# A change to a kernel

A Trainium2 kernel in raw Bass. Each change is traced through the code before it is run; then its result is given, and at the end why.

## The inputs

From the reference program:

~~~python
D_MODEL = 1024
BATCH = 1
SEQ = 512
DEPTH = 2
N_MIXERS = 2
N_CONV = (DEPTH + 1) // 2
N_ATTN = DEPTH // 2
CONV_WIDTH = 31
N_HEADS = 8
HEAD_DIM = D_MODEL // (2 * N_HEADS)
V_DIM = 2 * HEAD_DIM
Q_BLOCK = 128
NUM_BUCKETS = 32
MAX_EXACT = NUM_BUCKETS // 2
MAX_DISTANCE = 128
D_FF = int(math.ceil(8 * D_MODEL / 3 / 256) * 256)
PLE_DIM = 256
EPS = 1e-6
CHUNK = 64
A_HEADS = 8
A_HEAD_DIM = 64
A_WIDTH = A_HEADS * A_HEAD_DIM
IDX_HEADS = 8
IDX_DIM = 64
TOPK_MAX = 256
B_WIDTH = 512
B_GROUPS = 8
SHORT_CONV = 3
C_WIDTH = 512
POOL_WINDOWS = (2, 4, 8, 16)
C_GROUPS = len(POOL_WINDOWS)
C_GROUP_DIM = C_WIDTH // C_GROUPS
D_HEADS = 8
D_NOPE = 64
D_ROPE = 32
D_V = 64
Q_LORA = 384
KV_LORA = 256
ROPE_BASE = 10000.0
D_FF_2 = 2816
FFN_CONV = 3
LN_EPS = 1e-5
RMS_EPS = 1e-6
DN_ALPHA = (2 * DEPTH) ** 0.25
DN_BETA = (8 * DEPTH) ** -0.25
NEG = -1e30
EVEN_IN = sum(EVEN_SIZES)
EVEN_OUT = A_WIDTH + B_WIDTH
ODD_SIZES = (C_WIDTH, Q_LORA, KV_LORA, D_ROPE)
N_ODD = DEPTH // 2
def setup_inputs(seed=0):
    out = dict(first_inputs(seed))
    for name, value in second_inputs(seed + 1).items():
        if name != "x":
            out[name + "_2"] = value
    return out
def setup_inputs(seed=0):
    import zlib
    import numpy as np
    out = dict(_drawn_inputs(seed))
    spreads = {}
    factors = {'attn_lambda_k2': 2.992,
     'ple_norm_g': 3.713,
     'ada_b_2': 3.18,
     'ln_mix_g_2': 3.728,
     'ln_mix_b_2': 3.979,
     'ln_ffn_g_2': 3.982,
     'ln_ffn_b_2': 4.013,
     'q_norm_g_2': 8.0,
     'w_uq_2': 4.317,
     'kv_norm_g_2': 8.0}
    for name, (base, spread) in spreads.items():
        noise = np.random.default_rng([zlib.crc32(name.encode()), seed]).standard_normal(out[name].shape)
        drawn = base * np.exp(spread * noise) if base else spread * noise
        out[name] = __import__('jax').numpy.asarray(drawn.astype(out[name].dtype))
    for name, factor in factors.items():
        out[name] = (out[name] * factor).astype(out[name].dtype)
    return out
~~~

## The kernel

This version passes the check below. Parts that the changes do not touch are left out, as marked.

~~~python
import math
from contextlib import ExitStack
import concourse.bass as bass
import numpy as np
from concourse import mybir
F32 = mybir.dt.float32
F32R = mybir.dt.float32r
ALU = mybir.AluOpType
ACT = mybir.ActivationFunctionType
AX = mybir.AxisListType
P = 128
S = 512
D = 1024
DC = D // P
# ... lines 15 to 31 left out
QK_DIM = NOPE + ROPE
# ... lines 33 to 69 left out
    def stage(name, slots, tiles_of_slot, transfers=1):
# ... lines 71 to 118 left out
class Step:
    def __init__(self, first, counter=None, unroll=0):
        self.first, self.counter, self.unroll = first, counter, unroll
    def at(self, f):
        if self.counter is None:
            return f(self.first)
        return f(self.first) + self.counter * (f(self.first + self.unroll) - f(self.first))
def run_steps(engine, n, body, unroll=4, peel=0, tail=0):
    for j in range(min(peel, n)):
        body(Step(j))
    turns = (n - peel - tail) // unroll
    if turns > 1:
        with engine.Fori(0, turns) as i:
            for s in range(unroll):
                body(Step(peel + s, i, unroll))
    else:
        turns = 0
    for j in range(peel + turns * unroll, n):
        body(Step(j))
# ... lines 138 to 140 left out
    def next(self, sem, n=1):
        self.seen[sem.name] = self.seen.get(sem.name, 0) + n
        return self.seen[sem.name]
    def take(self, sem, n):
        return self.next(sem, n) - n
class Chain:
    def __init__(self, engine, sem):
        self.engine, self.sem = engine, sem
        self.base = self.local = 0
        self.per, self.step_base = 0, 0
    def begin(self, per):
        self.base += self.local
        self.local, self.per = 0, per
# ... lines 154 to 161 left out
    def __call__(self, instruction, open_=0):
# ... lines 163 to 165 left out
def build(nc, a, out):
    stages, landed_due, tiles_after, split_no, slot_width, hi_free = plan_slots()
    n_slots = len(slot_width)
    with ExitStack() as ctx:
# ... lines 170 to 176 left out
        def sem(name):
            return ctx.enter_context(nc.semaphore(name))
# ... lines 179 to 193 left out
        norm_gain, norm_shift = sb("norm_gain", 3 * DC), sb("norm_shift", 3 * DC)
        ps = ctx.enter_context(nc.psum_tensor("ps", [P, 8, S], F32))
        bias_rows = nc.dram_tensor("bias_rows", [HEADS, 640], F32).ap()
        def chunk(t, c, n=1):
            return t[:, c * S:(c + n) * S]
# ... lines 199 to 215 left out
        ident, flip, ones, ones64 = const("ident"), const("flip"), const("ones"), const("ones64")
        key_fold, chunkmask, ahead = const("key_fold"), const("chunkmask"), const("ahead")
        eps_rms, eps_ln = con[:, CONST_AT["eps"]:CONST_AT["eps"] + 1], con[:, CONST_AT["eps"] + 1:CONST_AT["eps"] + 2]
        sq = [chunk(tmp, 0), chunk(tmp, 1)]
        sum1, sum2 = chunk(tmp, 2), chunk(tmp, 3)
        rinv = [chunk(tmp, 4), chunk(tmp, 5)]
# ... lines 222 to 225 left out
        conv_out = arena[:, 0:DC * S]
# ... lines 227 to 263 left out
        def tap_diag(c, t):
            at = pe_base[c] + t
            src, at = (diag_early, at) if c < 5 else (diag_late, at - early_taps)
# ... lines 267 to 281 left out
        index_raw = rinv[0]
# ... lines 283 to 291 left out
        qkv_root, value_root = sum2, small[:, 8:12]
# ... lines 293 to 307 left out
        stat_done = sem("stat_done")
        half_chain = sem("half_chain")
        x_free = sem("x_free")
        mean_done = sem("mean_done")
# ... lines 312 to 317 stand in the diff
        index_copied, index_turned = sem("index_copied"), sem("index_turned")
        lat_ready = sem("lat_ready")
        key_turned = sem("key_turned")
        key_folded = sem("key_folded")
# ... lines 322 to 336 left out
        pe_taps_done = sem("pe_taps_done")
# ... lines 338 to 348 left out
        d_chain, a_chain = sem("d_chain"), sem("a_chain")
# ... lines 350 to 389 left out
        def _(sp):
# ... lines 391 to 396 left out
            def load(name, sources, unroll=4, only=None):
                k0, slots, _ = stages[name]
                def body(st):
# ... lines 400 to 402 left out
                    for dst, src in sources(st, raw[s]):
                        sp.dma_start(dst, src).then_inc(landed[s], 16)
# ... lines 405 to 491 left out
            sp.wait_ge(tile_done, stages["e_out"][2] + 1)
# ... lines 493 to 505 left out
        def _(pe):
# ... lines 507 to 535 left out
            def stage_gemm(name, x=(xu, xu), kc=(DC, DC), wait=True, behind=None, order=range(DC), stat=None, drain=False):
                t0 = stages[name][2]
                cols = plain_cols if name in PLAIN else pair_cols
                last = stages[name][1] - 1
# ... lines 540 to 554 left out
                def body(st):
# ... lines 556 to 583 left out
                rest(name, body, last - 1 if drain else last)
                if drain:
                    drained()
            def rest(name, body, count):
                turns = count // 4
                if turns > 1:
                    with pe.Fori(0, turns) as i:
                        for s in range(4):
                            body(Step(1 + s, i, 4))
                else:
                    turns = 0
                for j in range(1 + 4 * turns, 1 + count):
                    body(Step(j))
            def stage_down(name):
                t0 = stages[name][2]
                x0 = n.take(x_ready, HC)
                def body(st):
# ... lines 601 to 608 left out
                run_steps(pe, DC, body, 4)
            def rms_stat(adds=9):
                n.take(squared, DC)
                pe.wait_ge(summed, n.next(summed, adds))
                pe.matmul(ps[:, 4], ones, sum2, start=True, stop=True).then_inc(stat_done, 1)
            def ln_stat(last_chunk, chunk_made, chunks=()):
                n.take(summed, DC - 1)
                for c, x in enumerate(chunks):
                    pe.wait_ge(h_ready, c + 1)
                    pe.matmul(ps[:, 4], ones, x, start=c == 0, stop=False)
# ... lines 619 to 628 stand in the diff
                ln_stat(chunk(h, DC - 1), lambda: pe.wait_ge(tile_used, BANKS + stages[name][2] + DC))
            def mod_vector():
                pe.wait_ge(ada_summed, n.next(ada_summed))
                rows = ada_rows.rearrange("p (c q) -> p c q", q=4)
# ... lines 633 to 635 left out
            def values(name):
                t0 = stages[name][2]
                def body(st):
# ... lines 639 to 647 left out
                run_steps(pe, stages[name][1], body, 4)
            def attention(kind, behind_first=None):
# ... lines 650 to 652 left out
                def score_tiles(g):
                    nonlocal item
                    for comp in range(C):
                        for b in range(NB):
# ... lines 657 to 659 left out
                            elif item >= 4:
# ... lines 661 to 709 left out
            def qkv_attention():
# ... lines 711 to 714 left out
                m0, c0 = n.take(mixed, 4 * G), n.take(o_copied, G)
# ... lines 716 to 769 left out
                def weigh(g):
# ... lines 771 to 773 left out
                    if g > 0:
                        pe.wait_ge(o_copied, c0 + g)
# ... lines 776 to 785 left out
                def stat(g):
# ... lines 787 to 789 left out
                    pe.matmul(ps[:, stat_bank(g)], ones, chunk(act, 8 + g), start=True, stop=True).then_inc(stat_done, 1)
# ... lines 791 to 858 left out
            pe.matmul(ps[:, 3, 0:2], ones[0:64, :], lam[0:64, 0:2], start=True, stop=True).then_inc(bias_mm, 1)
# ... lines 860 to 872 left out
            ln_stat(chunk(conv_out, DC - 1), lambda: pe.wait_ge(h_ready, DC), [chunk(conv_out, c) for c in range(DC - 1)])
# ... lines 874 to 926 left out
            def gate_behind_scores():
                gate_slot(1)
                pe.wait_ge(tile_used, stages["e_out"][2] + BANKS)
# ... lines 930 to 936 left out
            def lat_stats(chunks):
                for i in chunks:
                    pe.wait_ge(squared, n.next(squared))
                    pe.matmul(ps[:, 4 if i < 3 else 5], ones, sq[i % 2], start=i in (0, 3), stop=i in (2, 4)).then_inc(stat_done, 1)
# ... lines 941 to 971 left out
            def pool_products():
# ... lines 973 to 978 left out
                pe.wait_ge(tile_used, stages["o_out"][2] + BANKS)
# ... lines 980 to 988 left out
        def _(dve):
# ... lines 990 to 1001 left out
            def sums_add(c, base):
# ... lines 1003 to 1007 left out
                else:
                    dve.tensor_tensor(sum2 if c == DC - 1 else square_sum_bank, square_sum_bank, sq[c % 2], ALU.add).then_inc(summed, 1)
            def low(t, hi, lo, count):
                dve.wait_ge(hi_done, count)
                dve.tensor_tensor(lo, t, hi.bitcast(F32), ALU.subtract).then_inc(x_ready, 1)
            def low_u(c, count, t=None):
                low(sq[c % 2] if t is None else t, chunk(u_hi, c), chunk(u_lo, c), count)
            def rms_apply(gain, gain_at):
                full = [ps[:, 6], ps[:, 7]]
# ... lines 1017 to 1019 left out
                for c in range(DC + 1):
                    if c < DC:
                        if c >= 2:
                            dve.wait_ge(x_ready, x0 + c - 1)
                        dve.scalar_tensor_tensor(full[c % 2], chunk(h, c), pcol(gain, gain_at + c), ps[:, 5],
                                                 ALU.mult, ALU.mult).then_inc(t_ready, 1)
# ... lines 1026 to 1053 stand in the diff
                    operand_low(DC - 1)
            def mixer_gains():
                for i, (name, at, sh) in enumerate((("ln_mix", 0, 24), ("ln_ffn", 0, 48), ("ln_mix", DC, 72))):
                    cut_ = slice(i * DC, (i + 1) * DC)
                    col = lambda s: par[:, PARAM_AT[f"{name}_{s}"] + at:PARAM_AT[f"{name}_{s}"] + at + DC]
                    scale_cols, shift_cols = mod[:, sh + 8:sh + 16], mod[:, sh:sh + 8]
                    link(dve.tensor_tensor(norm_gain[:, cut_], col("g"), scale_cols, ALU.mult))
                    link(dve.tensor_tensor(norm_shift[:, cut_], col("b"), scale_cols, ALU.mult))
                    link(dve.tensor_tensor(norm_shift[:, cut_], norm_shift[:, cut_], shift_cols, ALU.add))
                dve.sem_inc(gains_ready, 1)
            def residual(name, bias=None, gate=None, first=True, sums=True, scaled=False, gain=None, between=None):
                t0 = stages[name][2]
                ln = gate is not None
                base = sums_begin() if sums and not ln else None
                if ln and sums:
# ... lines 1069 to 1071 left out
                if ln and first and name != "e_out":
                    dve.wait_ge(h_new, n.next(h_new, DC))
                link.begin(1 if (ln and first) or scaled else 0)
                def body(st):
                    if not (ln and sums):
# ... lines 1077 to 1079 left out
                    if ln:
                        g = mod[:, gate + st.first:gate + st.first + 1] if st.counter is None else \
                            mod[:, bass.ds(st.at(lambda j: gate + j), 1)]
                        if first:
                            t = act_tmp[st.first % 2]
                            link(dve.tensor_scalar(t, bank, g, None, ALU.mult))
                            dve.scalar_tensor_tensor(hc, hc, DN_ALPHA, t, ALU.mult, ALU.add).then_inc(tile_used, 1)
                        else:
                            dve.scalar_tensor_tensor(hc, bank, g, hc, ALU.mult, ALU.add).then_inc(tile_used, 1)
                        if sums:
                            dve.wait_ge(tile_used, st.at(lambda j: BANKS + t0 + j + 1))
                    elif bias is not None:
                        dve.scalar_tensor_tensor(hc, bank, pcol_at(bias, st, lambda j: j), hc,
                                                 ALU.add, ALU.add).then_inc(tile_used, 1)
                    elif scaled:
                        link(dve.tensor_tensor(bank, bank, rinv[0], ALU.mult))
                        dve.tensor_tensor(hc, bank, hc, ALU.add).then_inc(tile_used, 1)
                    else:
                        dve.tensor_tensor(hc, bank, hc, ALU.add).then_inc(tile_used, 1)
# ... lines 1099 to 1102 left out
                def sums_in_psum(c, hc):
                    for k, src in ((0, hc), (1, sq[c % 2])):
# ... lines 1105 to 1114 left out
                        if c == DC - 2:
                            dve.sem_inc(sums_ready, 1)
                if gain:
                    i0, _ = n.take(hi_done, DC), n.take(x_ready, DC)
                    def operand_low(c):
                        dve.wait_ge(hi_done, i0 + c + 1)
                        dve.scalar_tensor_tensor(chunk(u_lo, c), chunk(h, c), pcol(gain[0], gain[1] + c), chunk(u_hi, c).bitcast(F32),
                                                 ALU.mult, ALU.subtract).then_inc(x_ready, 1)
# ... lines 1123 to 1149 left out
            def ada_step(layer, st, jj):
# ... lines 1151 to 1161 left out
                if s == 3:
# ... lines 1163 to 1169 left out
                    dve.tensor_reduce(rows, ada_turned.rearrange("p (b n) -> p b n", n=TURN), AX.X, ALU.add).then_inc(ada_fold, 1)
            def up_stage(i, part):
# ... lines 1172 to 1177 left out
                def body(st):
                    ada_link.step(st)
                    bank = read_tile(st, lambda j: t0 + 2 * j)
                    dve.tensor_tensor(act_tmp[st.first % 2], bank, rinv[0], ALU.mult).then_inc(gate_scaled, 1)
# ... lines 1182 to 1196 left out
            def up_conv_stage(i, layer, part):
# ... lines 1198 to 1201 left out
                def body(st):
# ... lines 1203 to 1216 left out
                    dve.tensor_tensor(sq[par_], act_tmp[par_], rinv[par_], ALU.mult).then_inc(t_ready, 1)
# ... lines 1218 to 1221 left out
            def ple_stage(i, sums):
# ... lines 1223 to 1229 left out
                def scale(j):
                    link.step(Step(j))
                    dve.tensor_tensor(act_tmp[j % 2], one_tile(t0 + 2 * j), rinv[0], ALU.mult).then_inc(gate_scaled, 1)
                def add(j):
# ... lines 1234 to 1236 left out
                    dve.tensor_tensor(chunk(h, j), bank, chunk(h, j), ALU.add).then_inc(tile_used, 2)
                def operand_low(c):
                    dve.wait_ge(hi_done, i0 + c + 1)
                    if sums:
                        dve.scalar_tensor_tensor(chunk(u_lo, c), chunk(h, c), pcol("attn_norm_g", c), chunk(u_hi, c).bitcast(F32),
                                                 ALU.mult, ALU.subtract).then_inc(x_ready, 1)
# ... lines 1243 to 1246 left out
                    dve.tensor_tensor(chunk(u_lo, c), full_bank[c % 2], chunk(u_hi, c).bitcast(F32), ALU.subtract).then_inc(x_ready, 1)
# ... lines 1248 to 1272 left out
            def qkv_attention():
# ... lines 1274 to 1291 left out
                def logits(g, blocks):
# ... lines 1293 to 1298 left out
                    for b in blocks:
                        for comp in range(2):
                            nk, at = (b + 1) * P, 384 - b * P
                            dve.wait_ge(scores_ready, n.next(scores_ready))
                            dve.tensor_tensor_reduce(probs("diff", g, comp, b), ps[:, 4 + comp, 0:nk], bias_tab[g % 2][:, at:at + nk], -1.0, 3e38,
                                                     ALU.add, ALU.min, nmax[:, 4 * comp + b:4 * comp + b + 1]).then_inc(max_done, 1)
# ... lines 1305 to 1317 left out
                def mix(g):
                    for b in range(NB):
# ... lines 1320 to 1323 left out
                        dve.scalar_tensor_tensor(probs("diff", g, 0, b), probs("diff", g, 1, b), rowinv[:, 4 + b:5 + b],
                                                 probs("diff", g, 0, b), ALU.mult, ALU.add).then_inc(mixed, 1)
# ... lines 1326 to 1370 left out
            def attention(kind, beside=None):
# ... lines 1372 to 1389 left out
                def mix(g):
                    for b in range(NB):
                        dve.wait_ge(scaled, s0 + 4 * g + b + 1)
                        dve.scalar_tensor_tensor(probs(kind, g, 0, b), probs(kind, g, 1, b), rowinv[:, 4 + b:5 + b],
                                                 probs(kind, g, 0, b), ALU.mult, ALU.add).then_inc(mixed, 1)
                for g in range(G + 4 if norm else G + 3):
                    if C == 2 and g == G:
                        mix(G - 1)
                    if g < G:
                        for i in range(4 * C):
# ... lines 1400 to 1406 left out
                            if kind == "dsa":
                                if i == 0 and g >= 2:
                                    dve.wait_ge(turned, t0 + 4 * (g - 1))
                                dve.tensor_tensor_reduce(probs(kind, g, 0, b), bank, masks[:, b * S:b * S + (b + 1) * P], -1.0, 3e38,
                                                         ALU.add, ALU.min, nmax[:, i:i + 1]).then_inc(max_done, 1)
# ... lines 1412 to 1440 left out
                    if norm and 0 <= g - 3 < G:
                        dve.wait_ge(rinv_done, n.next(rinv_done))
                        o = act_tmp[(g - 3) % 2]
                        dve.scalar_tensor_tensor(o, o, lam[:, 7:8], rinv[(g - 3) % 2], ALU.mult, ALU.mult).then_inc(t_ready, 1)
# ... lines 1445 to 1447 left out
            dve.tensor_copy(sum2, sq[0]).then_inc(summed, 1)
            for c in range(1, DC):
                dve.wait_ge(squared, q0 + c + 1)
                dve.wait_ge(summed, c)
                dve.tensor_tensor(sum2, sum2, sq[c % 2], ALU.add).then_inc(summed, 1)
# ... lines 1453 to 1475 left out
            def square_sum(c):
# ... lines 1477 to 1482 left out
                if c == DC - 2:
                    dve.sem_inc(sums_ready, 1)
# ... lines 1485 to 1532 left out
            for i in range(2):
                if i == 0:
                    dve.wait_ge(bias_stored, 16)
                for part in "ab":
                    up_stage(i, part)
                    if part == "a":
                        dve.wait_ge(p_rounded, i + 1)
                        dve.tensor_tensor(p_lo[:], p_sb[:, 0:2 * S], p_hi[:].bitcast(F32), ALU.subtract).then_inc(p_ready, 1)
# ... lines 1541 to 1650 left out
                link(dve.tensor_copy(pool_in[g][:, 16:], one_tile(stages["o_in"][2] + 6 + g)))
                dve.sem_inc(tile_used, 1)
            def pool_means(g):
                win = WINDOWS[g]
                src, k = pool_in[g], 1
                while k < win:
# ... lines 1657 to 1659 left out
                    src, k = dst, 2 * k
# ... lines 1661 to 1713 left out
            residual("o_out", gate=48 + 16)
            ln_apply(h)
            for part in "ab":
                up_conv_stage(3, 1, part)
                residual(f"down3{part}", gate=48 + 40, first=part == "a", sums=part == "b")
            ln_apply(h, last=True)
        @block.gpsimd
        def _(pool):
            inverses = [0]
            def low_halves(name, first, last):
                k0 = stages[name][0]
                def body(st):
                    j = first + st.first
                    at = lambda x: k0 + first + x
                    r, width = (k0 + j) % RING, slot_width[k0 + j]
# ... lines 1729 to 1735 stand in the diff
                    pool.wait_ge(inv_done, inverses[0])
                    for b in range(NB):
                        m = probs(kind, g, 0, b)
                        pool.tensor_scalar(m, m, rowinv[:, b:b + 1], None, ALU.mult).then_inc(scaled, 1)
            def side_sums(c):
                acc = side_acc[c % 2]
                for i in range(1, SIDE_TAPS[c]):
# ... lines 1743 to 1746 left out
                    pool.tensor_tensor(acc, acc, side_prod[m % 3], ALU.add).then_inc(side_added, 1)
# ... lines 1748 to 1752 left out
            low_halves("pw1", 0, 1)
            pool.wait_ge(con_landed, 16)
            pool.wait_ge(par_landed, 16)
            for c in range(5):
                build_taps(c, diag_early[:, pe_base[c] * P:(pe_base[c] + PE_TAPS[c]) * P], diag_early_built)
                if c == 1:
                    low_halves("pw1", 1, 2)
            for c in range(DC):
                if c < DC - 2:
                    low_halves("pw1", c + 2, c + 3)
                else:
                    low_halves("pw2", c + 2 - DC, c + 3 - DC)
                side_sums(c)
# ... lines 1766 to 1771 stand in the diff
                    continue
                if name in QKV_UNITS[2:]:
                    continue
                if name == "wo":
                    after = (QKV_UNITS + ("wo", "wo"))[2:]
                    for i in range(HEADS + 1):
                        units = head_units(i)
                        nexts = [after[QKV_UNITS.index(u)] for u in units]
                        if len(units) == 2:
                            low_halves(nexts[0], 0, 1)
                        if i >= 1:
                            normalise("diff", (i - 1,))
                        if nexts[-1] == "wo":
                            if i == HEADS:
                                pool.wait_ge(mixed, 4 * HEADS)
                            low_halves("wo", i - HEADS + 1, i - HEADS + 2)
                        else:
                            low_halves(nexts[-1], 0, 1)
                    low_halves(name, 2, slots)
                elif name in ("e_out", "o_out"):
# ... lines 1792 to 1799 stand in the diff
            link = Chain(sc, a_chain)
            def tile_ready(st, f):
                sc.wait_ge(tile_done, st.at(lambda j: f(j) + 1))
                return ps[:, f(st.first) % BANKS]
            def squares(wait, src, ln, loop=True):
                s0 = n.take(summed, DC - 1 if ln else 9)
                def body(st):
                    wait(st)
                    if loop or st.first >= 2:
                        sc.wait_ge(summed, st.at(lambda j: s0 + (j - 1 if ln else j)))
                    sc.activation(sq[st.first % 2], chunk_at(src, st, lambda j: j), ACT.Square).then_inc(squared, 1)
                if loop:
                    run_steps(sc, DC, body, 4)
                else:
                    for c in range(DC):
                        body(Step(c))
            def split(k):
# ... lines 1817 to 1824 left out
                sc.activation(w_hi(slot)[:, 0:width], raw[slot % RING][:, 0:width], ACT.Copy).then_inc(w_rounded, 1)
            def split_after(name, st):
                k0 = stages[name][0]
                split((st, lambda j: k0 + j + HI_RING))
            def high(dst, src):
                sc.activation(dst, src, ACT.Copy).then_inc(hi_done, 1)
# ... lines 1831 to 1834 left out
            def residual(name, ln, per=2, gain=None):
                ln_table_ahead()
                t0 = stages[name][2]
                def wait(st):
                    if st.first % per == per - 1 and st.first < DC - 1 and not (name == "wo" and st.first == 1):
                        split_after(name, Step(st.first // per))
                    sc.wait_ge(tile_used, BANKS + t0 + st.first + 1)
                if gain is None:
                    squares(wait, h, ln, loop=False)
                else:
                    s0 = n.take(summed, 9)
                    n.take(x_ready, DC)
                    def operand_high(c):
                        sc.activation(chunk(u_hi, c), chunk(h, c), ACT.Copy, scale=pcol(gain[0], gain[1] + c)).then_inc(hi_done, 1)
                    for c in range(DC):
                        if name in ("pw2", "wo") and c == DC - 2:
                            for k in range(DC - 2):
                                left_chunk(k)
                                operand_high(k)
                        wait(Step(c))
                        if c == DC - 1:
                            sc.wait_ge(tile_used, BANKS + t0 + DC)
                        sc.wait_ge(summed, s0 + c)
                        sc.activation(sq[c % 2], chunk(h, c), ACT.Square).then_inc(squared, 1)
                        if name in ("pw2", "wo") and c >= DC - 2:
                            if c == DC - 2:
                                left_chunk(c)
                            operand_high(c)
                        if name.startswith("down"):
# ... lines 1864 to 1869 stand in the diff
                    sc.wait_ge(stat_done, n.next(stat_done))
                    inverse_root(ps[:, 4], 1.0 / D, eps_rms, rinv[0])
            def splits(name):
                for j in range(stages[name][1]):
                    split_after(name, Step(j))
            def inverse_root(src, scale, eps, to, done=rinv_done, mark=None, root=None):
                link(sc.activation(to, src, ACT.Ln, bias=eps, scale=scale))
                if mark is not None:
                    sc.sem_inc(mark, 1)
                sc.activation(to if root is None else root, to, ACT.Exp, scale=-0.5).then_inc(done, 1)
            def rms():
                link.begin(0)
                sc.wait_ge(stat_done, n.next(stat_done))
                inverse_root(ps[:, 4], 1.0 / D, eps_rms, rinv[0])
                n.take(x_ready, DC)
# ... lines 1885 to 1896 stand in the diff
                    sc.wait_ge(xn_ready, n.next(xn_ready))
                    x = chunk(src, c)
                    if last:
                        sc.activation(x, x, func, bias=shift(c), scale=gain(c)).then_inc(h_out, 1)
                        continue
                    link(sc.activation(chunk(u_hi, c), x, func, bias=shift(c), scale=gain(c)))
# ... lines 1903 to 1912 stand in the diff
                    sc.wait_ge(x_ready, n.seen.get(x_ready.name, 0) - 1)
                n.next(x_ready)
                sc.activation(sq[c % 2], src, func, bias=bias, scale=scale)
# ... lines 1916 to 1928 stand in the diff
                    bank = tile_ready(st, lambda j: t0 + 2 * j + which)
                    sc.wait_ge(tile_used, st.at(lambda j: BANKS + t0 + 2 * j - 2))
                    bias = pcol_at("conv_b_pw1", st, lambda j: DC + j) if biased else con[:, CONST_AT["zero"]:CONST_AT["zero"] + 1]
                    sc.activation(act_tmp[st.first % 2], bank, func, bias=bias).then_inc(act_done, 1)
                return body
            def scaled_gates(func, count):
                a0 = n.take(gate_scaled, count)
                def body(st):
# ... lines 1937 to 1939 left out
                return body
            def ada_load(layer, st, jj):
                first = jj(st.first)
                s_ = first % 4
                for kk in range(2):
                    if first >= 1:
                        sc.wait_ge(ada_used, st.at(lambda j: 2 * (layer * 24 + jj(j) - 1) + kk + 1))
                    at = st.at(lambda j: (jj(j) - s_) // 4 * D)
                    cols = slice(at, at + D) if st.counter is None else bass.ds(at, D)
                    rows = a["ada_w"][layer][(2 * s_ + kk) * P:(2 * s_ + kk + 1) * P]
                    sc.dma_start(ada_slot[kk], rows[:, cols]).then_inc(ada_landed[kk], 16)
            def swiglu(i, part):
# ... lines 1952 to 1956 left out
                def body(st):
                    gate(st)
                    split_after(name, st)
# ... lines 1960 to 1964 left out
            def conv_taps(i, layer, part):
# ... lines 1966 to 1972 left out
                def body(st):
                    for k, (y, at) in enumerate([(act_tmp[st.first % 2], z), (rinv[st.first % 2], FC + z)]):
                        bank = tile_ready(st, lambda j: t0 + 2 * j + k)
                        tap = pcol_at("ffn_conv_w", st, lambda j: layer * 132 + (at + j) * 3 + 2)
                        sc.activation(y, bank, ACT.Copy, scale=tap).then_inc(act_done, 1)
# ... lines 1978 to 1984 left out
            def attention(kind, beside=None):
# ... lines 1986 to 1992 left out
                for g in range(G + 4 if norm else G + 3):
                    if g < G:
# ... lines 1995 to 1999 left out
                        for i in range(4 * C):
# ... lines 2001 to 2004 left out
                            sc.activation(to, logits, ACT.Exp, bias=nmax[:, i:i + 1], scale=sign, accum_out=rowsum[:, i:i + 1]).then_inc(exp_done, 1)
# ... lines 2006 to 2008 left out
                    if 0 <= g - 1 < G:
                        for kc in (1, 2):
# ... lines 2011 to 2013 left out
                            sc.activation(probs_t(kind, g - 1, kc), ps[:, kc % 2, 0:(NB - kc) * P], ACT.Copy).then_inc(turned_act, 1)
# ... lines 2015 to 2030 left out
            def qkv_attention():
# ... lines 2032 to 2037 left out
                def exps(g, blocks):
                    if blocks[0] == 0 and g > 0:
                        sc.wait_ge(inv_done, g)
                    for b in blocks:
                        for comp in range(2):
# ... lines 2043 to 2045 left out
                            sc.activation(to, to, ACT.Exp, bias=nmax[:, i:i + 1], scale=-1.0, accum_out=rowsum[:, i:i + 1]).then_inc(exp_done, 1)
                def turned_out(g, kc):
# ... lines 2048 to 2050 left out
                    sc.activation(probs_t("diff", g, kc), ps[:, turned_bank(g, kc), 0:(NB - kc) * P], ACT.Copy).then_inc(turned_act, 1)
# ... lines 2052 to 2057 left out
                for i in range(G + 3):
# ... lines 2059 to 2099 left out
                    if i < G:
                        for t in range(2):
                            sc.activation(rinv[t], rinv[t], ACT.Exp, scale=-0.5).then_inc(qk_root, 1)
                    for g in {G + 1: (), G + 2: (G - 2, G - 1)}.get(i, (i - 3,) if i >= 3 else ()):
                        root = chunk(act, 8 + g)
                        sc.activation(root, root, ACT.Exp, scale=-0.5).then_inc(rinv_done, 1)
# ... lines 2106 to 2132 left out
            def conv_square(c):
# ... lines 2134 to 2136 left out
                sc.activation(sq[c % 2], chunk(conv_out, c), ACT.Square).then_inc(squared, 1)
            for c in range(DC):
# ... lines 2139 to 2145 left out
                for i in range(SIDE_TAPS[c]):
# ... lines 2147 to 2149 left out
                    if i == 0:
                        if c >= 2:
                            sc.wait_ge(side_used, c - 1)
                        sc.activation(side_acc[c % 2], x, ACT.Identity, bias=pcol("conv_dw_b", c), scale=tap).then_inc(side_ready, 1)
# ... lines 2154 to 2156 left out
                    sc.activation(side_prod[m % 3], x, ACT.Copy, scale=tap).then_inc(side_ready, 1)
# ... lines 2158 to 2162 left out
            for i in range(2):
# ... lines 2164 to 2166 left out
                sc.activation(p_hi[:], p_sb[:, 0:2 * S], ACT.Copy).then_inc(p_rounded, 1)
# ... lines 2168 to 2175 left out
                if i == 1:
# ... lines 2177 to 2180 left out
                    def operand_half(c):
                        src, scale, shift = chunk(h, c), mod[:, 8 + c:9 + c], mod[:, c:c + 1]
# ... lines 2183 to 2188 left out
                        sc.activation(full_bank[c % 2], src, ACT.Identity, bias=shift, scale=scale).then_inc(hi_done, 1)
# ... lines 2190 to 2204 left out
                def operand_high(c):
                    sc.activation(chunk(u_hi, c), chunk(h, c), ACT.Copy, scale=pcol("attn_norm_g", c)).then_inc(hi_done, 1)
# ... lines 2207 to 2236 left out
            for t in range(8):
                bank, to = tile_ready(Step(0), lambda _: stages["e_qk"][2] + t), even_q if t < 4 else even_k
                for r in range(2):
                    rows = slice(64 * r, 64 * r + 64)
                    sc.activation(to(2 * (t % 4) + r)[rows], bank[rows], ACT.Copy, scale=64 ** -0.5 if t < 4 else 1.0).then_inc(tile_used if r else even_copied, 1)
                sc.wait_ge(tile_used, BANKS + stages["e_qk"][2] + t + 1)
                sc.sem_inc(even_copied, 1)
                if t % 2:
                    split_after("e_qk", Step(t // 2))
            vv = v_sb[:, 0:NB * S].rearrange("p (b n) -> p b n", b=NB)
            for t in range(4):
                bank = tile_ready(Step(0), lambda _: stages["e_v"][2] + t)
                sc.activation(vv[:, 2 * (t % 2):2 * (t % 2) + 2, t // 2 * 256:(t // 2 + 1) * 256],
                              bank.rearrange("p (b n) -> p b n", b=2), ACT.Copy).then_inc(tile_used, 1)
                sc.wait_ge(tile_used, BANKS + stages["e_v"][2] + t + 1)
                sc.sem_inc(even_copied, 1)
                if t % 2:
                    split_after("e_v", Step(t // 2))
            sc.wait_ge(relu_used, 3 * HEADS)
            t0 = stages["e_conv"][2]
            for j in range(4):
                bank = tile_ready(Step(0), lambda _: t0 + 2 * j)
                sc.wait_ge(tile_used, BANKS + t0 + 2 * j - 2)
                sc.activation(act_tmp[j % 2], bank, ACT.Copy).then_inc(act_done, 1)
                split_after("e_conv", Step(j))
# ... lines 2262 to 2264 left out
            def gated_high(g, first=y0):
                if g in (1, 2):
                    sc.wait_ge(tile_done, stages["e_out"][2])
                    for t in (2 * g - 2, 2 * g - 1):
# ... lines 2269 to 2281 stand in the diff
            def lat_square(i):
                sc.wait_ge(tile_used, BANKS + t0 + i + 1)
                if i >= 2:
                    sc.wait_ge(stat_done, st0 + i - 1)
                sc.activation(sq[i % 2], lat[i], ACT.Square).then_inc(squared, 1)
            split_after("o_in", Step(0))
            lat_square(0)
            lat_square(1)
            split_after("o_in", Step(1))
            lat_square(2)
            lat_square(3)
            split_after("o_in", Step(2))
            lat_square(4)
            sc.wait_ge(stat_done, st0 + 3)
            inverse_root(ps[:, 4], 1.0 / QL, eps_rms, rinv[0])
            sc.wait_ge(stat_done, st0 + 5)
            inverse_root(ps[:, 5], 1.0 / KVL, eps_rms, rinv[1])
            sc.wait_ge(key_folded, 1)
            for hd in range(HEADS):
                sc.activation(act[NOPE:P, (8 + hd) * S:(9 + hd) * S], ps[NOPE:P, 6], ACT.Copy).then_inc(key_copied, 1)
            split(stages["o_out"][0])
            split(stages["o_out"][0] + 1)
            y0, x0 = n.take(t_ready, 4), n.take(x_ready, 4)
            def pooled(g):
                if g in (1, 2):
                    for i in (2 * g - 2, 2 * g - 1):
# ... lines 2308 to 2315 stand in the diff
            residual("down3b", True, 1)
            ln(eps_ln, h, ACT.Identity, lambda c: pcol("ln_ffn_g", DC + c), lambda c: pcol("ln_ffn_b", DC + c), last=True)
def constant_arrays():
    p = np.arange(P)
# ... lines 2320 to 2328 left out
    cols = [ident, ident[::-1], np.ones((P, P), np.float32), ones64, key_fold, chunkmask, ahead,
            np.broadcast_to(counts, (P, 64)), np.tile(np.eye(TURN, dtype=np.float32), (4, 1)), np.full((P, 1), EPS_RMS, np.float32), np.full((P, 1), EPS_LN, np.float32),
# ... lines 2331 to 2336 left out
    scale = np.float32(QK_DIM ** -0.5)
    q_table = np.concatenate([np.full((NOPE, S), scale), cos * scale, cos * scale, -sin * scale, sin * scale])
# ... lines 2339 to 2414 left out
~~~

## The check

Each version is built for the chip and then run in the instruction-level simulator with its race detector on. The run must end, and the outputs must be finite and agree with the reference within bounds. A version can fail by a data race, a semaphore race, a deadlock, NaN or inf, wrong values, a read of memory that it has not written, or a refusal by the build. The simulator fills memory that was never written with NaN and refuses most reads of bytes that still belong to an earlier tile. The race detector takes semaphore waits and drains, with what follows from them, as order. Queue order serves between TensorE's matmuls and transposes, except in the row-tile case below; on another engine it does not order a compute instruction's write after an earlier compute instruction's read, whatever the distance. It also counts as data races, when nothing orders them, two engines on one PSUM bank and 32-partition quadrant, reads included; two matmuls from different row tiles of one tiling mode into one bank and quadrant; and two Pool instructions in which different Q7 cores both read or both write the same 16 partitions, the cores being counted from each operand's start partition. A wait on an engine's compute instruction covers its earlier compute instructions. Most reads of SBUF or PSUM bytes last written under another tensor's name are refused, padding included.

## Change 1, to the kernel above

~~~diff
--- before.py
+++ after.py
@@ -312,6 +312,8 @@
         sums_ready = sem("sums_ready")
         var_stat = sem("var_stat")
         h_new = sem("h_new")
+        mean_copied = sem("mean_copied")
+        centred = sem("centred")
         gains_ready = sem("gains_ready")
         odd_ready, index_ready = sem("odd_ready"), sem("index_ready")
         even_copied, rows_landed = sem("even_copied"), sem("rows_landed")
@@ -619,10 +621,12 @@
                 if not chunks:
                     pe.wait_ge(sums_ready, n.next(sums_ready))
                     pe.matmul(ps[:, 4], ones, sum1, start=True, stop=False)
+                pe.wait_ge(sums_ready, n.next(sums_ready))
+                if chunks:
+                    chunk_made()
+                pe.matmul(ps[:, 5], ones, sum2, start=True, stop=False)
                 chunk_made()
                 pe.matmul(ps[:, 4], ones, last_chunk, start=False, stop=True).then_inc(stat_done, 1)
-                pe.wait_ge(sums_ready, n.next(sums_ready))
-                pe.matmul(ps[:, 5], ones, sum2, start=True, stop=False)
                 pe.wait_ge(squared, n.next(squared, DC))
                 pe.matmul(ps[:, 5], ones, sq[1], start=False, stop=True).then_inc(var_stat, 1)
             def residual_stat(name):
@@ -1026,28 +1030,26 @@
                     if c >= 1:
                         low_u(c - 1, i0 + c, full[(c - 1) % 2])
             def ln_apply(src, last=False):
-                var, root, full = sum2, ps[:, 6], ps[:, 7]
+                var, root, full = ps[:, 5], ps[:, 6], ps[:, 7]
                 i0 = n.take(hi_done, 0 if last else DC)
                 n.take(x_ready, 0 if last else DC)
-                def centre(c):
-                    link(dve.scalar_tensor_tensor(chunk(src, c), ps[:, 4], -1.0 / D, chunk(src, c), ALU.mult, ALU.add))
+                c0 = n.take(centred, DC // 2)
                 def operand_low(c):
                     dve.wait_ge(hi_done, i0 + c + 1)
                     dve.tensor_tensor(chunk(u_lo, c), full, chunk(u_hi, c).bitcast(F32), ALU.subtract).then_inc(x_ready, 1)
                 dve.wait_ge(mean_done, n.next(mean_done))
-                centre(0)
-                centre(1)
                 dve.wait_ge(var_stat, n.next(var_stat))
-                link(dve.scalar_tensor_tensor(var, ps[:, 5], 1.0 / D, rinv[1], ALU.mult, ALU.subtract))
+                link(dve.scalar_tensor_tensor(var, var, 1.0 / D, rinv[1], ALU.mult, ALU.subtract))
                 link(dve.tensor_scalar(var, var, 0.0, None, ALU.max))
                 dve.sem_inc(var_done, 1)
-                centre(2)
-                centre(3)
+                dve.wait_ge(mean_copied, n.next(mean_copied))
+                for c in range(DC // 2):
+                    link(dve.scalar_tensor_tensor(chunk(src, c), ps[:, 4], -1.0 / D, chunk(src, c), ALU.mult, ALU.add))
                 dve.wait_ge(rinv_done, n.next(rinv_done))
                 for c in range(DC):
+                    if c >= DC // 2:
+                        dve.wait_ge(centred, c0 + c - DC // 2 + 1)
                     dve.tensor_tensor(chunk(src, c), chunk(src, c), root, ALU.mult).then_inc(xn_ready, 1)
-                    if c + 4 < DC:
-                        centre(c + 4)
                     if c and not last:
                         operand_low(c - 1)
                 if not last:
@@ -1729,7 +1731,13 @@
                     pool.wait_ge(w_rounded, st.at(lambda x: split_no[at(x)]))
                     pool.tensor_tensor(w_lo[r][:, 0:width], raw[r][:, 0:width], w_hi(k0 + j)[:, 0:width].bitcast(F32),
                                        ALU.subtract).then_inc(w_ready, 1)
-                run_steps(pool, last - first, body, 4, tail=1 if name == "o_in" else 0)
+                run_steps(pool, last - first, body, 4)
+            means = [0]
+            def centre(src):
+                means[0] += 1
+                pool.wait_ge(mean_copied, means[0])
+                for c in range(DC // 2, DC):
+                    pool.tensor_tensor(chunk(src, c), chunk(src, c), sum1, ALU.add).then_inc(centred, 1)
             def normalise(kind, heads=range(HEADS)):
                 for g in heads:
                     inverses[0] += 1
@@ -1766,6 +1774,7 @@
                 if c in (1, 2, 3):
                     at = pe_base[c + 4] - early_taps
                     build_taps(c + 4, diag_late[:, at * P:(at + PE_TAPS[c + 4]) * P], diag_late_built)
+            centre(conv_out)
             low_halves("pw2", 2, 4)
             for name, (_, slots, _) in stages.items():
                 if name in UNSPLIT or name in ("pw1", "pw2"):
@@ -1792,8 +1801,13 @@
                     low_halves(name, 0, 2)
                     normalise({"e_out": "dsa", "o_out": "mla"}[name])
                     low_halves(name, 2, slots)
+                elif name in ("up2a", "o_in", "up3a"):
+                    low_halves(name, 0, 1)
+                    centre(h)
+                    low_halves(name, 1, slots)
                 else:
                     low_halves(name, 0, slots)
+            centre(h)
         @block.scalar
         def _(sc):
             n = Tally()
@@ -1864,6 +1878,8 @@
                             operand_high(c)
                     if name in ("pw2", "wo"):
                         n.next(x_free, DC - 1)
+                if gain is None:
+                    return lambda: split_after(name, Step(DC // per - 1))
                 split_after(name, Step(DC // per - 1))
                 if gain is not None:
                     link.begin(0)
@@ -1885,12 +1901,15 @@
                 for c in range(DC):
                     sc.wait_ge(t_ready, n.next(t_ready))
                     high(chunk(u_hi, c), sq[c % 2])
-            def ln(eps, src, func, gain, shift, then=None, last=False):
+            def ln(eps, src, func, gain, shift, then=None, last=False, beside=None):
                 link.begin(0)
                 sc.wait_ge(stat_done, n.next(stat_done))
                 sc.activation(rinv[1], ps[:, 4], ACT.Square, scale=1.0 / D).then_inc(mean_done, 1)
+                sc.activation(sum1, ps[:, 4], ACT.Copy, scale=-1.0 / D).then_inc(mean_copied, 1)
+                if beside:
+                    beside()
                 sc.wait_ge(var_done, n.next(var_done))
-                link(sc.activation(sum2, sum2, ACT.Ln, bias=eps))
+                link(sc.activation(sum2, ps[:, 5], ACT.Ln, bias=eps))
                 sc.activation(ps[:, 6], sum2, ACT.Exp, scale=-0.5).then_inc(rinv_done, 1)
                 x0 = n.take(x_ready, 0 if last else DC)
                 for c in range(DC):
@@ -1903,10 +1922,8 @@
                     if c:
                         sc.wait_ge(x_ready, x0 + c)
                     sc.activation(ps[:, 7], x, func, bias=shift(c), scale=gain(c)).then_inc(hi_done, 1)
-                    if then and 1 <= c <= 4:
-                        then(c - 1)
                 if then:
-                    for c in range(4, DC):
+                    for c in range(DC):
                         then(c)
             def operand(c, src, func, bias, scale=1.0):
                 if c >= 2:
@@ -1916,13 +1933,13 @@
                 sc.activation(chunk(u_hi, c), src, func, bias=bias, scale=scale).then_inc(hi_done, 1)
             def to_mixer(c, sh, scl):
                 operand(c, chunk(h, c), ACT.Identity, mod[:, sh + c:sh + c + 1], mod[:, scl + c:scl + c + 1])
-            def mixer_ln(i, name, at):
+            def mixer_ln(i, name, at, beside):
                 column = lambda t: lambda c: t[:, i * DC + c:i * DC + c + 1]
                 def new_h(c):
                     sc.activation(chunk(h, c), chunk(h, c), ACT.Identity, bias=pcol(f"{name}_b", at + c), scale=pcol(f"{name}_g", at + c)).then_inc(h_new, 1)
                 if i == 0:
                     sc.wait_ge(gains_ready, 1)
-                ln(eps_ln, h, ACT.Identity, column(norm_gain), column(norm_shift), new_h)
+                ln(eps_ln, h, ACT.Identity, column(norm_gain), column(norm_shift), new_h, beside=beside)
             def gates(name, func, which, biased=False):
                 t0 = stages[name][2]
                 def body(st):
@@ -2269,13 +2286,11 @@
                         sc.wait_ge(t_ready, first + t + 1)
                         high(chunk(u_hi, 4 + t), chunk(act, E_CV + t))
             attention("dsa", gated_high)
-            residual("e_out", True)
-            mixer_ln(0, "ln_mix", 0)
+            mixer_ln(0, "ln_mix", 0, residual("e_out", True))
             conv_taps(2, 0, "a")
             splits("down2a")
             conv_taps(2, 0, "b")
-            residual("down2b", True, 1)
-            mixer_ln(1, "ln_ffn", 0)
+            mixer_ln(1, "ln_ffn", 0, residual("down2b", True, 1))
             link.begin(0)
             t0 = stages["o_in"][2]
             st0 = n.take(stat_done, 5)
@@ -2308,8 +2323,7 @@
                         sc.wait_ge(t_ready, y0 + i + 1)
                         high(chunk(u_hi, i), pool_in[i][:, 16:])
             attention("mla", pooled)
-            residual("o_out", True)
-            mixer_ln(2, "ln_mix", DC)
+            mixer_ln(2, "ln_mix", DC, residual("o_out", True))
             conv_taps(3, 1, "a")
             splits("down3a")
             conv_taps(3, 1, "b")
~~~

### Trace

1. The hunks in order.
- Semaphores `mean_copied` and `centred` are new.
- `ln_stat` on PE issues the `ps[:, 5]` product of `sum2` before the closing `ps[:, 4]` product. With `chunks`, `chunk_made()` runs first.
- `ln_apply` keeps the variance in `ps[:, 5]`, centres chunks 0..3 on DVE, and waits `centred` for chunks 4..7.
- `low_halves` loses `tail=1` for `o_in`. Pool gets `centre(src)`, called after the conv loop, inside `up2a`, `o_in` and `up3a`, and at the end.
- ACT `residual` without gain returns its last split as a lambda. `ln` copies `-mean` into `sum1`, runs `beside`, reads Ln from `ps[:, 5]`, and runs all of `then` after the loop. The `mixer_ln` calls pass the lambda.

2. PE order. For `e_out`: wait the first `sums_ready`, `sum1` product into bank 4, wait the second `sums_ready`, `sum2` product into bank 5, wait `tile_used` for the eighth tile, last product with `stat_done`, wait `squared`, then `sq[1]` with `var_stat`. Could the second `sums_ready` need `stat_done`? DVE increments it under `if c == DC - 2`, after the squares of chunk 6. Those need ACT's `squared`, which waits on `tile_used` and `summed`. ACT takes `stat_done` inside `ln`, later. There is no cycle. With chunks the count is still one `sums_ready`, and the repeated `chunk_made()` waits on a value already met.

3. Bank 5 is now written before the last residual tile is consumed. Can a gemm tile sit there? Tiles use `f % BANKS`, and the passing code opened bank 4 with `sum1` before that same tile wait, which fits a tile ring below bank 4. The lines of `sums_in_psum` that name its banks are left out. Its square sum ends at the second `sums_ready`, on which PE waits before writing bank 5. In the conv case the added `chunk_made()` holds the product behind `h_ready` of DC.

4. Variance in PSUM. `dve.scalar_tensor_tensor(var, var, 1.0 / D, rinv[1], ...)` has one PSUM tensor and one SBUF tensor, which respects the Trainium skill's PSUM page on at most one PSUM tensor input, and the output is fp32. DVE waits `var_stat` before touching bank 5 and `mean_done` before reading `rinv[1]`. Both writes are linked, then `var_done` lets ACT read bank 5. DVE next goes to bank 4 and ACT to banks 5 and 6. ACT writes `sum2` only after `var_done`, which follows PE's read of `sum2`. A later PE write of bank 5 follows the linked Ln, then `rinv_done`, DVE and `x_ready`.

5. Bank 4. ACT reads it twice: Square into `rinv[1]`, Copy into `sum1` with `mean_copied`. DVE's first read is after `dve.wait_ge(mean_copied, n.next(mean_copied))`, so the two readers never meet in the bank. No PE write follows until a later statistic, behind the linked centres.

6. `sum1`. PE's product reading it precedes the product that raises `stat_done`, so ACT's write is ordered. Pool reads it after `mean_copied`. The next DVE write of `sum1` comes after `ln_apply`, and DVE has waited all four `centred` by then. In the conv case the aliases of `side_prod` are left out. Even with an alias, the side sums reach `h_ready` and `stat_done` before ACT writes. It is written before every Pool read.

7. Pool's in-place writes of chunks 4..7. Earlier readers are ACT Square (covered by the wait on ACT's later `mean_copied`), DVE's sums (before `sums_ready`, then PE, then ACT), and PE's `chunk(h, 7)` or the conv chunks (before `stat_done`). Operands are all SBUF at partition 0, so each core stays on its own partitions, and PSUM is not touched. DVE at c = 4 waits `c0 + 1`, at c = 7 `c0 + 4`. Pool gives 1..4 in the first use and 17..20 in the fifth. The mean is subtracted once per chunk: DVE 0..3, Pool 4..7.

8. Counts. `ln_apply` calls: conv, `e_out`, `down2b`, `o_out`, `down3b`. Pool centres: `conv_out`, then in `up2a`, `o_in`, `up3a`, then the last: five, with the same sources. Whether `UNSPLIT` holds one of those names is not printed, though the removed `tail=1 if name == "o_in"` shows that `o_in` goes through `low_halves`.

9. Does Pool block in front of a centre? It first does `low_halves("up2a", 0, 1)`, needing the split of slot 0. ACT splits `k0+j+HI_RING` at j = 0, 1, 2 inside the `e_out` residual, and j = 3 now in `beside`, after `mean_copied`. If slot 0's split is the last one, Pool gets it from `beside`, which stands before `sc.wait_ge(var_done, ...)` and needs no centre. When `beside` runs, `mean_copied` is already out and Pool can move on. A split that needs a raw slot freed by up2a's own products would close a cycle, which takes `HI_RING` larger than `RING`. Both values are left out. The two splits done ahead for `o_out` suggest small rings.

10. Loop shapes. `low_halves(name, 1, slots)` shifts the trips. For eleven slots n = 10, turns = 2, covering slots 1..8, and `Step.at` is exact at its two points. Slots 9 and 10 are plain. Ring index repetition over four does not depend on the start. For `o_in`, ten tiles make about five slots, so n = 4, turns = 1 and everything is unrolled. An odd last width cannot fall in a loop.

11. The lambda. `residual("down3b", True, 1)` drops it. The split it held is for a slot past the last stage, so no weight lacks its high half. The other three lambdas are run by `beside`. Callers of `residual` in left-out lines that have no gain cannot be checked. The printed `pw2`, `wo` and `down` branches with gain keep the direct split.

12. `then` after the loop. `new_h(c)` writes `chunk(h, c)`, read before by ACT into `ps[:, 7]` and by a linked `u_hi` write. At c = 7 ACT waits `x0 + 7`, which comes from DVE after `hi_done` of chunk 6, so reads of chunks 0..6 are finished. Chunk 7's read of `h` is followed by `new_h(0)` to `new_h(6)`, then `new_h(7)`, with no printed wait. Is that new? Before, `new_h(4)` to `new_h(6)` stood in between, also without a wait, and that order met the same detector. The access pair is the same, and the change neither adds nor removes an ordering edge. It remains a small doubt. `h_new` is still eight per call and is awaited only by the next first residual, which comes after all of it.

13. Weighing. No fault is found on the printed lines. The riskiest new access is Pool's write of `chunk(h, c)` and read of `sum1`, closed by `pool.wait_ge(mean_copied, means[0])` on one side and `dve.wait_ge(centred, c0 + c - DC // 2 + 1)` on the other. Remaining doubt lies in the ring sizes of step 9 (deadlock) and hidden callers. The forecast is a pass.

Verdict before the run: it passes the check (chance of passing: 77 in 100).

### Result

The version passed the check. It also gave the right result on a Trainium2 chip.

## Why change 1 passed

A near version failed with a data race:

~~~text
PsumBankConflict: PSUM bank conflict (core 0): DVE READ(ps) and the earlier PE WRITE(ps) both use PSUM bank 5, partitions 0-31, and nothing orders them: the earlier instruction is PE instruction #449 and engine DVE is only synchronized with PE instructions through #441.
Prior Instruction I-1247 :  PE Matmult wait:S[sums_ready]>=1 out=[dt.float32@ps_set+2560:[[4096, 128], [1, 512]]] in=[dt.float32@tmp_66_set+1536:[[4096, 128], [1, 512]], dt.float32@con_68_set+256:[[995, 128], [1, 128]]] start_tensor_calc=True stop_tensor_calc=False tile_size=(128, 128) tile_position=(0, 0) 
[cut]
~~~

From that version to this one:

~~~diff
--- before.py
+++ after.py
@@ -623,4 +623,6 @@
                     pe.matmul(ps[:, 4], ones, sum1, start=True, stop=False)
                 pe.wait_ge(sums_ready, n.next(sums_ready))
+                if chunks:
+                    chunk_made()
                 pe.matmul(ps[:, 5], ones, sum2, start=True, stop=False)
                 chunk_made()
~~~

The weak place is the conv LayerNorm, where PE now issues `pe.matmul(ps[:, 5], ones, sum2, start=True, stop=False)` ahead of the bank 4 product that closes the mean. At that point `sums_ready` says only that DVE has the sums it announces at `if c == DC - 2`. It does not say that DVE has finished with bank 5.

The near version lacks the first `if chunks: chunk_made()`. Its message shows PE #449 waiting only on `sums_ready` >= 1 and writing bank 5 (`ps_set+2560`, 5 x 512), with `sum2` as input (`tmp` + 1536). A DVE read of bank 5 is synchronized with PE only through #441. That read is likely part of the last conv chunk's work, whose lines are left out. In this version `chunk_made` is `lambda: pe.wait_ge(h_ready, DC)`, so PE writes bank 5 only after all eight conv chunks are made.

The rule, in the message and on the PSUM page, is that two engines on one bank and quadrant need an order. In the new variance code, DVE waits `var_stat` before using bank 5, and ACT waits `var_done` before its Ln. Pool's centring is held by `mean_copied` before and `centred` after. The near version on a chip: not run.

The trace in hindsight. The forecast was right. Step 3 decided it: the added `chunk_made()` puts the bank 5 product behind `h_ready` of DC. It did not name the DVE read that makes this necessary. Steps 3, 6, 8, 9 and 11 rested partly on left-out lines: the residual sum banks, the `side_prod` aliases, `UNSPLIT`, `RING` and `HI_RING`, and hidden callers of `residual`. Step 12 left chunk 7's read before `new_h(7)` with no printed wait and leaned on the earlier code. The run settles these doubts for the simulator: no deadlock, no race reported, right values; the chip run also gave the right result.

To carry over. When an accumulation's first matmul is moved ahead of another product, list the waits that stood before it. Check that those remaining cover the last access of its PSUM bank by another engine, not only the readiness of its input.
